# A change to a kernel

A Trainium2 kernel in raw Bass. Each change is traced through the code before it is run; then its result is given, and at the end why.

## The inputs

From the reference program:

~~~python
D_MODEL = 1024
BATCH = 1
SEQ = 256
DEPTH = 2
DEC_BATCH = 1
DEC_SEQ = 512
PAST_LEN = 128
N_MEM = 256
HY_WIDTH = 512
HY_CONV = 3
HY_EMB = 33
HY_BANDS = (HY_EMB - 1) // 2
HY_ORDER = 64
HY_DECAY_TARGET = 1e-2
HY_FAST_PCT = 0.3
HY_SLOW_PCT = 1.5
SSM_WIDTH = 512
SSM_HEAD_DIM = 64
SSM_HEADS = SSM_WIDTH // SSM_HEAD_DIM
SSM_GROUPS = 2
SSM_STATE = 128
SSM_CONV = 5
SSM_CHUNK = 128
BC_WIDTH = SSM_GROUPS * SSM_STATE
XBC_WIDTH = SSM_WIDTH + 2 * BC_WIDTH
MIX_WIDTH = HY_WIDTH + SSM_WIDTH
IN_WIDTH = 3 * HY_WIDTH + SSM_WIDTH + XBC_WIDTH + 2 * SSM_HEADS
XA_HEADS = 4
XA_HEAD_DIM = D_MODEL // XA_HEADS
D_FF = 4 * D_MODEL
EPS = 1e-5
kernel_name = "hyena_ssd_parallel_encoder"
f32 = jnp.float32
~~~

The reference program's inputs, by name, type and shape:

~~~text
x_prompt: float32 [1, 256, 1024]
x_sample: float32 [1, 512, 1024]
mem_prompt: float32 [1, 256, 1024]
mem_sample: float32 [1, 256, 1024]
norm_mix: float32 [2, 1024]
w_in: float32 [2, 1024, 3088]
hy_conv_w: float32 [2, 3, 1536]
hy_conv_b: float32 [2, 1536]
hy_fw1: float32 [2, 33, 64]
hy_fb1: float32 [2, 64]
hy_fw2: float32 [2, 64, 64]
hy_fb2: float32 [2, 64]
hy_fw3: float32 [2, 64, 1024]
hy_fb3: float32 [2, 1024]
hy_sin_freq: float32 [2, 64]
hy_bias: float32 [2, 512]
hy_norm: float32 [2, 512]
ssm_conv_w: float32 [2, 5, 1024]
ssm_conv_b: float32 [2, 1024]
ssm_dt_bias: float32 [2, 2, 8]
ssm_A_log: float32 [2, 2, 8]
ssm_D: float32 [2, 8]
ssm_norm: float32 [2, 512]
w_out: float32 [2, 1024, 1024]
norm_xattn: float32 [2, 1024]
norm_mem: float32 [2, 1024]
w_q: float32 [2, 1024, 1024]
w_kv: float32 [2, 1024, 2048]
w_o: float32 [2, 1024, 1024]
norm_mlp: float32 [2, 1024]
w_up: float32 [2, 1024, 4096]
w_down: float32 [2, 4096, 1024]
norm_final: float32 [1024]
~~~

## The kernel

This version passes the check below. Parts that the changes do not touch are left out, as marked.

~~~python
from contextlib import ExitStack
import numpy as np
import concourse.bass as bass
from concourse import mybir
F32 = mybir.dt.float32
F32R = mybir.dt.float32r
ALU = mybir.AluOpType
ACT = mybir.ActivationFunctionType
AX = mybir.AxisListType
P = 128
DEPTH = 2
D = 1024
KT = D // P
LP, LS = 256, 512
T = LP + LS
TT = T // P
# ... lines 17 to 24 left out
QUARTERS = 4
EPS = 1e-5
# ... lines 27 to 31 left out
C_IN, C_GATE, C_OUT, C_V0, C_K, C_V1, C_O, C_MLP = 0, 20, 24, 32, 36, 44, 48, 56
QUERY = 8
FAST = QUARTERS
CH = C_MLP + 16 * QUARTERS - 8 * FAST
STREAM = CH + QUERY + 8 * FAST
Q_LOADS = C_O // 2
IN_RAW = (QUERY // 2, QUERY // 4)
MLP_LOADS = tuple(C_MLP // 2 + n for n in IN_RAW)
LOADS = tuple(CH // 2 + 2 * FAST + n for n in IN_RAW)
AHEAD = 2
# ... lines 42 to 47 stand in the diff
PAR = {}
for _name, _n in (("g_next", 8), ("g_xa", 8), ("g_mem", 8), ("g_mlp", 8), ("hcw", 36), ("hcb", 12),
                  ("scw", 40), ("scb", 8), ("hbias", 4), ("hnorm", 4), ("snorm", 4), ("fb1", 1),
                  ("fb2", 1), ("freq", 1), ("dtb", 16), ("alog", 16), ("D", 8), ("fw1", 64), ("fw2", 64),
                  ("wdt", 128), ("g_mix", 8)):
    PAR[_name] = _off
    _off += _n
NPAR = _off
CONST = {n: i * P for i, n in enumerate(("ident", "upper", "lower", "maskf", "maskb", "ones"))}
# ... lines 57 to 74 left out
        self.eng, self.sem, self.base, self.n = eng, sem, 0, 0
    def link(self, ins):
        ins.then_inc(self.sem, 1)
        self.n += 1
        self.eng.wait_ge(self.sem, self.base + self.n)
SCRATCH = 4096
def build_trunk(nc, xT, memT, wstream, dft, fw3, params, consts, yT):
    ctx = ExitStack()
    with ctx:
        def sem(name):
            return ctx.enter_context(nc.semaphore(name))
        oF = SCRATCH + 128
        BASE = oF + 12288
        TB = 4 * KT * T
        oX, oA, oB = BASE, BASE + TB, BASE + 3 * TB
# ... lines 90 to 93 left out
        def place(name, shape, off, dt=F32):
            return nc.alloc_sbuf_tensor_at(name, shape, dt, offset=off)
# ... lines 96 to 102 left out
        X = place("X", [P, KT, T], oX)
        A_hi, A_lo = place("A_hi", [P, KT, T], oA, F32R), place("A_lo", [P, KT, T], oA + TB, F32R)
        B_hi, B_lo = place("B_hi", [P, KT, T], oB, F32R), place("B_lo", [P, KT, T], oB + TB, F32R)
        raw = place("raw", [P, AHEAD, D], oRAW)
        whi, wlo = place("whi", [P, 2, D], oHI, F32R), place("wlo", [P, 2, D], oLO, F32R)
# ... lines 108 to 110 left out
        rbc = small("rbc", [P, T])
        acc = small("acc", [P, T + 6])
        sq = small("sq", [P, T + 6])
        rmem_bc = small("rmem_bc", [P, M2])
        stat = small("stat", [P, 4, 8])
        rcol, rmem = small("rcol", [P, 8]), small("rmem", [P, 4])
# ... lines 117 to 120 left out
        oE = (at[0] + 255) // 256 * 256
# ... lines 122 to 158 left out
        dtf = place("dtf", [P, T], oB)
        cbs = sq[:, 0:256].rearrange("p (a b) -> p a b", a=2)
        dtw = place("dtw", [P, 4, 96], oB + 3072)
        dte = dtw[:, 1, :]
        m_hi, m_lo = place("m_hi", [P, KT, M2], oE, F32R), place("m_lo", [P, KT, M2], oE + 16384, F32R)
        mraw = place("mraw", [P, 2, M2], oE + 32768)
        kf = place("kf", [P, KT, M2], oA)
        vt = place("vt", [P, 4, D], oA + 16384)
        qfa = place("qfa", [P, 6, T], oE + 12288)
        qfb = place("qfb", [P, T], oA + 45056)
        prob = [place(f"prob{i}", [P, TT, NMEM], oA + 32768 + 6144 * i) for i in range(2)]
        probT = [place(f"probT{i}", [P, 2, T], oE + 32768 + 6144 * i) for i in range(2)]
        q_last = place("q_last", [P, T], oF)
# ... lines 172 to 178 stand in the diff
        q_prompt = place("q_prompt", [P, 4, LP // 2], oE + 4096)
        itab = place("itab", [P, 3, D], oB + 24576)
        yf = place("yf", [P, 4, T], oB + 36864)
        def combo(i):
            o = oA + 12288 * i if i < 4 else oE + 12288 * (i - 4)
            return tuple(place(f"mlp_{n}{i}", [P, 4, HALF_T], o + 6144 * j, F32R) for j, n in enumerate(("hi", "lo")))
        def query_combo(i, o):
            return tuple(place(f"q_{n}{i}", [P, 4, HALF_T], o + 6144 * j, F32R) for j, n in enumerate(("hi", "lo")))
        Q11, Q21, Q22, QT1, QT2, QT3, QT4 = q_combos = [query_combo(i, o) for i, o in enumerate(
            (oA + 32768, oB, oB + 12288, oE + 32768, oB + 24576, oB + 36864, oE))]
        q_quads = [[place(f"q_quad{i}", [P, HALF_T], o + 6144 + 4608) for i, o in enumerate(
            (oA + 32768, oE + 32768, oB, oB + 12288))], [place(f"q_quad{4 + i}", [P, HALF_T], oE + 16384 * (i // 2) + 1536 * (i % 2)) for i in range(4)]]
        spare = place("spare", [P, 512], oE + 30720)
# ... lines 192 to 232 left out
        G = [ctx.enter_context(nc.psum_tensor(f"G{i}", [P, 1024], F32)) for i in range(2)]
        M = [ctx.enter_context(nc.psum_tensor(f"M{i}", [P, 1024], F32)) for i in range(2)]
        PS, OUT_BANKS = (G[0], G[1], M[0]), (0, 1, 2, 1, 0, 1, 0, 1)
        MB = [M[0][:, 0:512], M[0][:, 512:1024], M[1][:, 0:512], M[1][:, 512:1024]]
        GB = [G[0][:, 0:512], G[0][:, 512:1024], G[1][:, 0:512], G[1][:, 512:1024]]
        def c_(name, a=0, b=P):
            o = CONST[name]
            return cst[:, o + a:o + b]
        def par_(name, i=0, n=1, rows=P):
            o = PAR[name] + i
            return par[0:rows, o:o + n]
        ident = c_("ident")
# ... lines 245 to 247 left out
        raw_in = [sem(f"raw_in{i}") for i in range(AHEAD)]
        ring_in = [sem(f"ring_in{i}") for i in range(2)]
        mem_in = [sem(f"mem_in{i}") for i in range(2)]
        fw3_in, out_done = sem("fw3_in"), sem("out_done")
        hi_done, neg_done, chunk_used = sem("hi_done"), sem("neg_done"), sem("chunk_used")
        half_used = sem("half_used")
        lo_in = [[sem(f"lo_in{s}_{h}") for h in range(2)] for s in range(2)]
        lo_first = sem("first_low_parts")
        psum_free = sem("psum_free")
        v_step = sem("vector_step")
        g_hi = sem("xg_hi")
        sq_done, acc_step = sem("square_done"), sem("acc_step")
        xg_mix = sem("xg_mix")
        st_sum, st_var, st_std, st_rc, st_bc, st_rbc = (sem(n) for n in (
# ... lines 262 to 283 left out
            "ssd_products", "cb_copied", "ssd_exp", "ssd_weights", "ssd_diag"))
        ssd_yf, xw_r, st_mm, h_up, off_mm, off_f, off_add = (sem(n) for n in (
            "ssd_diag_taken", "xw_ready", "state_product", "state_updated", "off_product", "off_taken", "off_added"))
        yg_r, yg_s, ys_v, ys_q, ys_r, ys_n, ys_t, ys_c, ys_hi = (sem(n) for n in (
            "gated_ready", "gated_square", "ssm_var", "ssm_std", "ssm_rcol", "ssm_scaled", "ssm_turned", "ssm_copied", "ssm_hi"))
        m_hid, m_lod = sem("mem_hi_done"), sem("mem_lo_done")
        v_ev = sem("v_evacuated")
        sc_mm, sc_max, p_exp, p_nrm, p_t, p_tc, o_mm, o_hi, o_lo = (sem(n) for n in (
            "scores", "score_max", "prob_exp", "prob_ready", "prob_turned", "prob_copied", "o_product", "o_hi", "o_ready"))
        out_r = sem("out_ready")
        c_src, c_hi, c_lo = sem("combination_ready"), sem("combination_hi"), sem("combination_lo")
        raw_b_in = [sem(f"raw_b_in{i}") for i in range(2)]
        u_mm, u_hi, u_dlo = (sem(n) for n in ("fast_product", "fast_hi", "fast_lo"))
        u_neg = [sem(f"fast_neg{i}") for i in range(3)]
        u_lo = [sem(f"fast_low_in{i}") for i in range(3)]
        u_s = sem("weight_sums")
        u_p1, u_p5, u_v, u_u1, u_c = sem("p1_copied"), sem("p5_copied"), sem("p5_p7_added"), sem("p1_p6_added"), sem("fast_sum")
        u_c11, u_sq, u_h, u_hh, u_hl = (sem(n) for n in ("c11_relu", "c11_square", "fast_hidden", "fast_hidden_hi", "fast_hidden_lo"))
        q_lo, q_ev = sem("query_weight_lo"), sem("query_evacuated")
        NORMS, ROOTS, COLS = 5, 4, 3
        def sc_bank(h, t):
            return (MB if h else GB)[t // 2][:, (t % 2) * 256:(t % 2) * 256 + 256]
        def gate_bank(t):
            return GB[t] if t < 4 else MB[t - 2]
        def tr_bank(i):
            return (GB[0], GB[1], MB[3])[i]
# ... lines 310 to 315 left out
        Z_BANKS = ((GB[2], GB[3]), (GB[0], GB[1]))
        Z_PAIRS = [G[i][:, :].rearrange("p (a b) -> p a b", a=2) for i in (1, 0)]
        INV_SAMPLE = MB
        INV_PROMPT = [GB[2 + j // 2][:, (j % 2) * 256:(j % 2) * 256 + 256] for j in range(4)]
        Y_BANKS = (MB[2], MB[3])
        B_BANKS = (MB[0], MB[1], MB[0])
        def ring_value(L, n):
# ... lines 323 to 328 stand in the diff
            g0 = CONST["g_first"]
            sp.dma_start(raw[:, 0, :], wstream[0]).then_inc(raw_in[0], 16)
            sp.dma_start(cst[:, g0:g0 + KT], consts[:, g0:g0 + KT]).then_inc(s_gain, 16)
            for k in range(KT):
                sp.dma_start(X[:, k, :], xT[k * P:(k + 1) * P, :]).then_inc(x_in[k], 16)
            sp.dma_start(raw[:, 1, :], wstream[1]).then_inc(raw_in[1], 16)
            sp.dma_start(cst[:, 0:g0], consts[:, 0:g0]).then_inc(s_cst, 16)
# ... lines 336 to 338 left out
            def chunks(L, first, number, skipped=0):
                with sp.Fori(0, number // AHEAD) as i:
                    for s in range(AHEAD):
                        c = i * AHEAD + (first + s)
                        sp.wait_ge(hi_done, c * 2 + (L * CH * 2 + 2))
                        sp.dma_start(raw[:, s, :], wstream[c + (L * STREAM + skipped + AHEAD)]).then_inc(raw_in[s], 16)
            for L in range(DEPTH):
                sp.dma_start(ring[0:33, 0, 0:T], dft[N_FEAT][0:33, 0:T]).then_inc(ring_in[0], 16)
                chunks(L, 0, C_GATE + 2)
                sp.wait_ge(psum_free, L * TILES + 20 + 2)
                sp.dma_start(fw3_fwd, fw3[L][0:66, 0:HY]).then_inc(fw3_in, 16)
                sp.dma_start(fw3_bwd, fw3[L][0:66, HY:D]).then_inc(fw3_in, 16)
                sp.dma_start(acc[64:66, 0:T], dft[N_FEAT][64:66, 0:T]).then_inc(fw3_in, 16)
                for k in range(2):
                    c, w = L * CH + C_GATE + 2 + k, L * STREAM + C_GATE + 2 + k
                    if k == 1:
                        sp.wait_ge(chunk_used, L * CH + (C_GATE + 2))
                        for n in range(3):
                            sp.dma_start(win[:, n, :], dft[N_WIN + n]).then_inc(win_in, 16)
                    sp.wait_ge(hi_done, c * 2 + 2)
                    sp.dma_start(raw[:, k, :], wstream[w + AHEAD]).then_inc(raw_in[k], 16)
# ... lines 360 to 369 left out
                for k in range(KT):
                    c = L * CH + C_OUT + k
                    sp.wait_ge(hi_done, c * 2 + 2)
                    sp.dma_start(raw[:, k % AHEAD, :], wstream[L * STREAM + C_OUT + k + AHEAD]).then_inc(raw_in[k % AHEAD], 16)
# ... lines 374 to 384 left out
                def query_raw(p, row, freed):
                    sp.wait_ge(q_lo, freed)
                    sp.dma_start(raw[:, row, :], wstream[first + 2 * p + row]).then_inc(raw_in[row], 16)
                sp.wait_ge(psum_free, L * TILES + T_O + 2)
                sp.wait_ge(chunk_used, L * CH + C_O)
# ... lines 390 to 399 left out
                for q in range(QUARTERS):
# ... lines 401 to 413 left out
                    pair(2, raw, raw_in)
                    pair(3, raw_b, raw_b_in)
                    pair(4, raw, raw_in)
                    for m in range(6 if L == DEPTH - 1 and q == QUARTERS - 1 else 8):
                        c = L * CH + C_MLP + 8 * q + m
                        sp.wait_ge(hi_done, c * 2 + 2)
                        sp.dma_start(raw[:, m % 2, :], wstream[w + 8 + m + AHEAD]).then_inc(raw_in[m % 2], 16)
# ... lines 421 to 430 stand in the diff
                for h in range(2):
# ... lines 432 to 437 stand in the diff
                for c in range(0 if L else AHEAD, C_MLP):
                    low_halves(L, c)
                for q in range(QUARTERS):
                    U, w = (L * FAST + q) * 4, L * STREAM + QUERY + C_MLP + 16 * q
                    def pair_low(p, i):
                        row, col = ((0, 0), (0, 1), (1, 1))[i]
# ... lines 444 to 452 left out
        def _(act):
            def split(s, c, halves=(0, 1)):
                for h in halves:
                    part = slice(h * 512, (h + 1) * 512)
                    act.wait_ge((half_used, chunk_used)[h], c + 1)
                    act.activation(wlo[:, s, part], raw[:, s, part], ACT.Copy, scale=-1.0).then_inc(neg_done, 1)
                    act.activation(whi[:, s, part], raw[:, s, part], ACT.Copy).then_inc(hi_done, 1)
            def high_part(L, c, halves=(0, 1)):
                s = (c + 2) % AHEAD
                load = (c + 2) // AHEAD + (IN_RAW[s] if c + 2 >= C_O else 0)
                act.wait_ge(raw_in[s], 16 * (L * LOADS[s] + load + 1))
                split(s, L * CH + c, halves)
            def gained(m, ready, dst_hi, gain, sq_n, square_first=False):
                act.wait_ge(*ready)
                if not square_first:
                    act.activation(dst_hi[:, m, :], X[:, m, :], ACT.Copy, scale=gain).then_inc(g_hi, 1)
                act.wait_ge(acc_step, sq_n + 1)
                act.activation(sq[:, 0:T], X[:, m, :], ACT.Square).then_inc(sq_done, 1)
                if square_first:
                    act.activation(dst_hi[:, m, :], X[:, m, :], ACT.Copy, scale=gain).then_inc(g_hi, 1)
            def std(value, cols=TT, load=False):
                if load:
                    act.preload_act_table(ACT.Sqrt)
                act.wait_ge(st_var, value)
                act.activation(stat[:, 1, 0:cols], stat[:, 0, 0:cols], ACT.Sqrt).then_inc(st_std, 1)
            def root(value):
                act.wait_ge(st_sum, value)
                act.activation(rbc[:, :], M[1][:, 256:1024], ACT.Sqrt, bias=c_("eps", 0, 1),
                               scale=1.0 / D).then_inc(st_std, 1)
            def first_chunk(s):
                act.wait_ge(raw_in[s], 16)
                for h in range(2):
                    part = slice(h * 512, (h + 1) * 512)
                    act.activation(whi[:, s, part], raw[:, s, part], ACT.Copy).then_inc(hi_done, 1)
            first_chunk(0)
            act.wait_ge(s_gain, 16)
            for m in range(KT):
                act.wait_ge(x_in[m], 16)
                act.activation(A_hi[:, m, :], X[:, m, :], ACT.Copy, scale=c_("g_first", m, m + 1)).then_inc(g_hi, 1)
            first_chunk(1)
            for m in range(KT):
                act.activation(x_sq[:, m, :], X[:, m, :], ACT.Square).then_inc(pre_sq, 1)
            for L in range(DEPTH):
                act.wait_ge(s_par, L * 16 + 16)
                act.activation(negA[:, :], par_("alog", 0, 16), ACT.Exp).then_inc(wdt_h, 1)
                for j in range(20):
# ... lines 499 to 514 left out
                    if j == 2:
                        act.wait_ge(f_arg, L * 2 + 1)
                        act.activation(acc[0:64, 0:T], acc[0:64, 0:T], ACT.Sin).then_inc(f_sin, 1)
# ... lines 518 to 686 left out
                for m in range(16):
# ... lines 688 to 703 left out
                    if m in (3, 15):
# ... lines 705 to 708 left out
                        for t in range(4):
                            act.activation(vt[:, t, h * 512:(h + 1) * 512], MB[t], ACT.Copy,
                                           scale=rmem[:, t:t + 1]).then_inc(v_ev, 1)
                def exps(h):
                    for i in range(3):
# ... lines 714 to 716 left out
                        for t in (2 * i, 2 * i + 1):
                            act.activation(prob[h % 2][:, t, :], sc_bank(h, t), ACT.Exp, bias=stat[:, 2, t:t + 1],
                                           scale=1.0 / 16.0, accum_out=stat[:, 3, t:t + 1]).then_inc(p_exp, 1)
                for i in range(28):
                    p, n = divmod(i, 7)
                    bank = (GB, MB)[p % 2]
# ... lines 723 to 765 left out
                def pair_neg(q, p, i):
# ... lines 767 to 769 left out
                    act.activation(w_low[i][:, :], quad(p, row, col), ACT.Copy, scale=-1.0).then_inc(u_neg[i], 1)
                def weight_high(q, j):
# ... lines 772 to 780 left out
                    act.activation(whi[:, s, part], src, ACT.Copy).then_inc(u_hi, 1)
                def square(m):
                    act.wait_ge(psum_free, L * TILES + (T_O + m + 3))
                    act.wait_ge(acc_step, L * 24 + (8 + m) + 1)
                    act.activation(sq[:, 0:T], X[:, m, :], ACT.Square).then_inc(sq_done, 1)
# ... lines 786 to 792 left out
                act.wait_ge(half_used, L * CH + C_O + 7)
# ... lines 794 to 796 left out
                act.wait_ge(chunk_used, L * CH + C_O + 7)
                weight_high(0, 1)
                pair_neg(0, 0, 2)
                act.wait_ge(half_used, L * CH + C_O + 8)
                weight_high(0, 2)
                act.wait_ge(chunk_used, L * CH + C_O + 8)
# ... lines 803 to 805 left out
                def fast_up(q):
                    U0 = (L * FAST + q) * 4
                    for i in range(28):
                        U, n = U0 + i // 7, i % 7
                        bank = (GB, MB)[i // 7 % 2]
# ... lines 811 to 813 left out
                        else:
                            s, part = part_of(i)
                            if i % 2 == 0:
                                act.wait_ge(raw_in[s], 16 * (L * LOADS[s] + MLP_LOADS[s] + 6 * q + 2 + 1))
                            act.activation(wlo[:, s, part], raw[:, s, part], ACT.Copy, scale=-1.0).then_inc(neg_done, 1)
                            act.activation(whi[:, s, part], raw[:, s, part], ACT.Copy).then_inc(hi_done, 1)
                        if n in (0, 5, 6) and i < 21:
                            pair_neg(q, i // 7 + 1, n // 3 if n < 6 else 2)
                        if n == 0:
                            act.wait_ge(u_c, 3 * U + 1)
                            act.activation(p_one, bank[0][:, 0:HALF_T], ACT.Copy).then_inc(u_p1, 1)
                        if n == 1:
                            act.activation(p_five, bank[1][:, 0:HALF_T], ACT.Copy).then_inc(u_p5, 1)
                        if n == 4:
                            act.activation(h_buf[1], bank[0][:, 0:HALF_T], ACT.Relu).then_inc(u_c11, 1)
                            act.wait_ge(u_c11, U + 4 * (L + 1) + 1)
                            act.activation(h_buf[1], h_buf[1], ACT.Square).then_inc(u_sq, 1)
                            act.wait_ge(u_sq, U + 1)
                        if n >= 3:
                            k, half, buf, ready = ((1, 1, 0, 1), (0, 0, 1, None), (0, 1, 0, 2), (1, 0, 1, 3))[n - 3]
                            if ready is not None:
# ... lines 835 to 853 stand in the diff
                            gained(m, (psum_free, L * TILES + (TILES - 8 + m + 3)), A_hi, par_("g_next", m), L * 24 + (16 + m), True)
                        if m < 6 or last:
                            first = MLP_LOADS[s] + 6 * q + 2
                            act.wait_ge(raw_in[s], 16 * (L * LOADS[s] + first + (m + 2) // 2 + 1))
                            split(s, c + m, (1,) if last and m == 7 else (0, 1))
                        else:
                            for i in ((0, 1), (2,))[m - 6]:
                                pair_neg(q + 1, 0, i)
                            for h in range(2):
                                act.wait_ge((half_used, chunk_used)[h], c + m + 1)
                                weight_high(q + 1, 2 * s + h)
                        if last and m < 7:
# ... lines 866 to 873 stand in the diff
            if n:
                pe.wait_ge(cb_c, L * 12 + n)
                pe.wait_ge(ssd_e, L * 24 + 2 * n)
            else:
                pe.wait_ge(wide_r, L * 2 + 2)
                pe.wait_ge(tab_r, L * 3 + 3)
                pe.wait_ge(x_c, L * 9 + 6)
# ... lines 881 to 913 left out
        def _(pe):
            mm, turn = pe.matmul, pe.transpose
# ... lines 916 to 919 left out
            def half_in(c, s, h):
                pe.wait_ge(hi_done, c * 2 + (h + 1))
                if isinstance(c, int) and c < AHEAD:
                    pe.wait_ge(lo_first, 2 * s + h + 1)
                else:
                    pe.wait_ge(lo_in[s][h], c * 8 - 8 * s)
            def tile(c, slot, t, tp, src, ready=None, hook=None, cols=HALVES, ks=(0, KT), hook_at=None, aside=False, only=None):
                if ks[0] == 0:
                    pe.wait_ge(psum_free, t + 1)
                for k in range(*ks):
# ... lines 930 to 933 left out
                    if ready is not None and ready[0] is u_hl:
                        pe.wait_ge(u_hl, ready[1] + k // 2 * 4 + 3 + k % 2)
                    elif ready is not None:
                        pe.wait_ge(ready[0], ready[1] + (k + 1))
                    w_hi, w_lo = (w[:, slot, k * P:(k + 1) * P] for w in (whi, wlo))
                    if aside:
                        w_hi, w_lo = (w[:, k * P:(k + 1) * P] for w in (wxh, wxl))
# ... lines 941 to 955 left out
            def stat_sum(cols=TT, squares=acc, bank=MB[0]):
                for t in range(cols):
                    last = mm(bank[:, t:t + 1], squares[:, t * P:(t + 1) * P], c_("ones", 0, 1), start=True, stop=True)
                last.then_inc(st_sum, 1)
# ... lines 960 to 963 left out
            def stat_bcast(value, r, cols=TT, dst=M[1][:, 256:1024]):
                pe.wait_ge(st_rc, value)
                for t in range(cols):
                    last = mm(dst[:, t * P:(t + 1) * P], r[:, t:t + 1].to_broadcast([P, P]), ident,
                              start=True, stop=True)
                last.then_inc(st_bc, 1)
            for L in range(DEPTH):
# ... lines 971 to 1242 left out
                out_tile(0, (4, 8), (y_rdy, L * 8), only="low")
                out_tile(1, (4, 8), only="low")
# ... lines 1245 to 1279 left out
                for j in range(28):
                    p, n = divmod(j, 7)
                    Q, V, bank = L * 4 + p, L * 20 + p, (GB, MB)[p % 2]
# ... lines 1283 to 1297 left out
                    for k in range(4):
                        w = part.start + k * P
                        w_hi, w_lo = whi[:, s, w:w + P], wlo[:, s, w:w + P]
# ... lines 1301 to 1352 left out
                def mlp_sum():
                    pe.wait_ge(acc_step, L * 24 + 17)
                    pe.wait_ge(u_c, L * FAST * 12 + 13)
                    stat_rows()
                def down(q):
                    for m in range(8):
                        tile(L * CH + C_MLP + 8 * q + m, m % 2, L * TILES + T_MLP + 8 * q + m, m % 2, xb,
                             (u_hl, 16 * (L * FAST + q)) if m == 0 else None, mlp_sum if q == 0 and m == 0 else None, hook_at=(6,))
                def fast_up(q):
                    U0 = (L * FAST + q) * 4
                    for p in range(4):
                        U, bank = U0 + p, (GB, MB)[p % 2]
                        V = U + 4 * (L + 1)
                        for n, (src, b) in enumerate(((B11, 0), (T1, 1), (T3, 3), (T2, 2), (B21, 0), (B22, 1), (T4, 3))):
                            j = 7 * p + n
                            s, part = part_of(j)
                            if p == 0 and n == 0:
                                pe.wait_ge(psum_free, L * TILES + T_MLP + 8 * q + 1)
                                pe.wait_ge(c_lo, L * 56 + 28 + 21)
                            if p == 0 and n == 2:
                                pe.wait_ge(psum_free, L * TILES + T_MLP + 8 * q + 2)
# ... lines 1374 to 1382 left out
                            out = bank[b][:, 0:HALF_T]
                            for k in range(4):
                                if q == 0 and p == 0 and k == 3:
                                    pe.wait_ge(c_lo, L * 56 + 28 + 21 + n + 1)
                                w = part.start + k * P
                                w_hi, w_lo = whi[:, s, w:w + P], wlo[:, s, w:w + P]
                                if n in (0, 4, 6):
                                    w_lo = w_low[n // 3][:, k * P:(k + 1) * P]
                                mm(out, w_hi, src[0][:, k, :], start=(n < 4 and k == 0), stop=False, skip_group_check=n > 3)
                                mm(out, w_hi, src[1][:, k, :], start=False, stop=False, skip_group_check=n > 3)
                                last = mm(out, w_lo, src[0][:, k, :], start=False, stop=(k == 3), skip_group_check=n > 3)
# ... lines 1394 to 1407 stand in the diff
            link = ch.link
            tt, ts, stt = dve.tensor_tensor, dve.tensor_scalar, dve.scalar_tensor_tensor
            def f(ap):
                return ap.bitcast(F32)
            def variance(value, cols=TT, scale=1.0 / D, bank=MB[0]):
                dve.wait_ge(st_sum, value)
                ts(stat[:, 0, 0:cols], bank[:, 0:cols], scale, EPS, ALU.mult, ALU.add).then_inc(st_var, 1)
            def over_root(n, spreads):
                dve.wait_ge(st_std, n)
                dve.reciprocal(rbc[:, :], rbc[:, :]).then_inc(st_rbc, 1)
                dve.wait_ge(st_rbc, spreads)
            def one_over(root, value, r, cols=TT):
                dve.wait_ge(st_std, root)
                dve.reciprocal(r[:, 0:cols], stat[:, 1, 0:cols]).then_inc(st_rc, 1)
                dve.wait_ge(st_rc, value)
# ... lines 1423 to 1425 left out
            def add_square(n, m):
                dve.wait_ge(sq_done, n + 1)
                if m == 0:
                    dve.tensor_copy(acc[:, 0:T], sq[:, 0:T]).then_inc(acc_step, 1)
                else:
                    tt(acc[:, 0:T], acc[:, 0:T], sq[:, 0:T], ALU.add).then_inc(acc_step, 1)
                dve.wait_ge(acc_step, n + 2)
            def residual(c, t, tp, m, scaled=False, dst=None, gain=None, ready=None, n_hi=None, n_sq=None, square_first=False):
                dve.wait_ge(chunk_used, c + 1)
                dve.wait_ge(psum_free, t + 2)
                out = PS[tp][:, AT:AT + T]
                if scaled:
                    link(tt(scaled_out[:, :], out, rbc[:, :], ALU.mult))
                    out = scaled_out[:, :]
                tt(X[:, m, :], X[:, m, :], out, ALU.add).then_inc(psum_free, 1)
                if dst is None:
                    return
                dve.wait_ge(psum_free, t + 3)
                if square_first:
                    add_square(n_sq, m)
                dve.wait_ge(g_hi, n_hi + 1)
                stt(out=dst[1][:, m, :], in0=X[:, m, :], scalar=gain, in1=f(dst[0][:, m, :]),
                    op0=ALU.mult, op1=ALU.subtract).then_inc(ready, 1)
                if not square_first:
                    add_square(n_sq, m)
            dve.memset(stat[:, 0, :], 0.0).then_inc(psum_free, 1)
            dve.memset(stat[:, 1, :], 0.0).then_inc(psum_free, 1)
            dve.memset(stat[:, 2, :], 0.0).then_inc(u_c, 1)
            dve.memset(wdt2[:, :, 1, :], 0.0).then_inc(wdt_z, 1)
            dve.wait_ge(psum_free, 2)
            def first_low(s):
                for h in range(2):
                    part = slice(h * 512, (h + 1) * 512)
                    dve.wait_ge(hi_done, 2 * s + h + 1)
                    tt(wlo[:, s, part], raw[:, s, part], f(whi[:, s, part]), ALU.subtract).then_inc(lo_first, 1)
# ... lines 1461 to 1466 left out
            for m in range(1, KT):
# ... lines 1468 to 1471 left out
                else:
                    ins.then_inc(acc_step, 1)
                    dve.wait_ge(acc_step, 1)
            dve.wait_ge(s_cst, 32)
            for L in range(DEPTH):
                dve.wait_ge(s_par, L * 16 + 16)
                dve.wait_ge(wdt_h, L + 1)
                tt(wdt2[:, :, 0, :], par_("wdt", 0, 128).rearrange("p (k c) -> p k c", k=KT),
                   par_("g_mix", 0, KT).rearrange("p (k c) -> p k c", c=1).to_broadcast([P, KT, 16]), ALU.mult).then_inc(wdt_l, 1)
# ... lines 1481 to 1484 left out
                def conv(j, i, taps, w, bias, dst, unpadded=None):
                    dve.wait_ge(chunk_used, L * CH + (j + 1))
# ... lines 1487 to 1812 left out
                def query_low(j):
                    p, n = divmod(j, 7)
                    Q, V = L * 4 + p, L * 20 + p
# ... lines 1816 to 1873 left out
                for i in range(28):
                    p, n = divmod(i, 7)
                    V, bank = L * 20 + p, (GB, MB)[p % 2]
# ... lines 1877 to 1931 left out
                def weight_low(q, j):
                    U, (p, n) = (L * FAST + q) * 4, divmod(j, 7)
                    V = U + 4 * (L + 1) + p
# ... lines 1935 to 1945 left out
                    if n in (1, 2, 3, 5):
                        dve.wait_ge(u_hi, 7 * V + n + 1)
                        src = a21 if n == 1 else a11
                        tt(wlo[:, s, part], src, f(whi[:, s, part]), ALU.subtract).then_inc(u_dlo, 1)
# ... lines 1950 to 1955 left out
                for m in range(KT):
# ... lines 1957 to 1960 left out
                    dve.wait_ge(psum_free, L * TILES + (T_O + m + 3))
# ... lines 1962 to 1966 left out
                def fast_up(q):
                    U0 = (L * FAST + q) * 4
                    for i in range(28):
                        U, n = U0 + i // 7, i % 7
                        V = U + 4 * (L + 1)
                        bank = (GB, MB)[i // 7 % 2]
                        def hidden(h):
                            dve.wait_ge(u_c, 3 * U + h + 1)
                            buf = h_buf[h // 3]
                            stt(out=buf, in0=buf, scalar=0.0, in1=buf, op0=ALU.max, op1=ALU.mult).then_inc(u_h, 1)
                        def hidden_low(k, half, buf, order):
                            dve.wait_ge(u_hh, 4 * U + order + 1)
                            where = (slice(None), 2 * (i // 7) + k, slice(half * HALF_T, (half + 1) * HALF_T))
                            tt(B_lo[where], h_buf[buf], f(B_hi[where]), ALU.subtract).then_inc(u_hl, 1)
                        if n in (2, 3, 5, 6):
                            dve.wait_ge(u_mm, 7 * (U0 + 4 * (L + 1)) + i + 1)
                        if n == 2:
                            dve.wait_ge(u_p5, V + 1)
                            tt(v_sum, p_five, bank[3][:, 0:HALF_T], ALU.add).then_inc(u_v, 1)
                        if n == 3:
                            tt(p_one, p_one, bank[2][:, 0:HALF_T], ALU.add).then_inc(u_u1, 1)
                            dve.wait_ge(u_u1, V + 1)
                            if U:
                                dve.wait_ge(u_hl, 4 * U - 1)
                            tt(h_buf[0], p_one, v_sum, ALU.add).then_inc(u_c, 1)
                            hidden(1)
                        if n == 5:
                            dve.wait_ge(u_hl, 4 * U + 1)
                            tt(h_buf[0], p_one, bank[1][:, 0:HALF_T], ALU.add).then_inc(u_c, 1)
                            hidden(2)
                        if n == 6:
                            dve.wait_ge(u_hl, 4 * U + 2)
                            tt(h_buf[1], p_one, bank[3][:, 0:HALF_T], ALU.add).then_inc(u_c, 1)
# ... lines 2000 to 2004 left out
                def correction():
                    dve.wait_ge(st_sum, L * NORMS + 5)
                    link(ts(scaled_out[:, :], M[1][:, 256:1024], 1.0 / D, EPS, ALU.mult, ALU.add))
                    link(tt(scaled_out[:, :], scaled_out[:, :], rbc[:, :], ALU.mult))
                    link(tt(scaled_out[:, :], scaled_out[:, :], rbc[:, :], ALU.mult))
                    link(dve.reciprocal(rbc[:, :], scaled_out[:, :]))
                def mlp_down(q):
                    c, t = L * CH + C_MLP + 8 * q, L * TILES + T_MLP + 8 * q
                    if q == 0:
                        correction()
                    for m in range(8):
                        if q < QUARTERS - 1 and m == 6:
                            weight_low(q + 1, 0)
# ... lines 2018 to 2047 stand in the diff
def rows_of(w):
    return w.reshape(4, 2, P, 512).transpose(0, 2, 1, 3).reshape(4, P, D)
def weight_stream(i):
    out = []
    for n in range(DEPTH):
        w_in, w_kv, up, down = i["w_in"][n], i["w_kv"][n], i["w_up"][n], i["w_down"][n]
# ... lines 2054 to 2058 left out
        out += list(rows_of(w_kv[:, D:D + 512])) + list(tiles_of(w_kv[:, 0:D])) + list(rows_of(w_kv[:, D + 512:]))
# ... lines 2060 to 2149 left out
def dft_stream():
# ... lines 2151 to 2154 left out
    for length, t0 in ((LP, 0), (LS, 2)):
# ... lines 2156 to 2164 left out
        low, high = np.log(1e-2) / 1.5, np.log(1e-2) / 0.3
# ... lines 2166 to 2215 left out
def kernel(**inputs):
# ... lines 2217 to 2230 left out
    yT = nc.dram_tensor("yT", (D, T), F32, kind="ExternalOutput").ap()
# ... lines 2232 to 2235 left out
~~~

## The check

Each version is built for the chip and then run in the instruction-level simulator with its race detector on. The run must end, and the outputs must be finite and agree with the reference within bounds. A version can fail by a data race, a semaphore race, a deadlock, NaN or inf, wrong values, a read of memory that it has not written, or a refusal by the build. The simulator fills memory that was never written with NaN and refuses most reads of bytes that still belong to an earlier tile.

## Change 1, to the kernel above

~~~diff
--- before.py
+++ after.py
@@ -42,6 +42,11 @@
 T_IN, T_OUT, T_K, T_O, T_MLP = 0, 20, 28, 36, 44
 TILES = T_MLP + 64 - 8 * FAST
 HALF_T = T // 2
+LATER = (T // 3, T)
+FIRST = (0, T // 3)
+PARTS = [(m, LATER) for m in range(KT)] + [(m, FIRST) for m in range(KT)]
+LAST_DOWN = (DEPTH - 1) * CH + C_MLP + 8 * (QUARTERS - 1)
+END_X, END_SQ, END_ACC = DEPTH * TILES - 6, DEPTH * 24 - 8, DEPTH * 24 - 7
 N_FEAT, N_WIN, N_FWD, N_INV = 0, 1, 4, 8
 DFT = N_INV + 3
 _off = 0
@@ -172,7 +177,9 @@
         p_one, p_five = (place(n, [P, HALF_T], oF + 4096 + 1536 * i)[:, :] for i, n in enumerate(("p_one", "p_five")))
         b12, b12_b11 = (place(n, [P, HALF_T], oF + 7168 + 1536 * i)[:, :] for i, n in enumerate(("b12", "b12_b11")))
         scaled_out = place("scaled_out", [P, T], oF + 7168)
-        outs = place("outs", [P, KT, T], oB)
+        outs = place("outs", [P, KT, T], oE)
+        end_hi = [place(f"end_hi{i}", [P, D], oA + 8192 * i, F32R) for i in range(KT - AHEAD)]
+        end_lo = [place(f"end_lo{i}", [P, D], oA + 8192 * i + 4096, F32R) for i in range(KT - AHEAD)]
         mem_sq, mem_acc = rbc[:, 0:M2], rmem_bc[:, :]
         x_sq = place("x_sq", [P, KT, T], oB)
         q_sample = place("q_sample", [P, 4, LS // 2], oE)
@@ -323,6 +330,10 @@
             if n == N_FEAT:
                 return L * 48 + 16
             return L * (48 if n % 2 == 0 else 32) + 16 * ((n - N_FWD) // 2 + (2 if n % 2 == 0 else 1))
+        def end_bank(i):
+            return GB[(2, 0, 3, 1)[i % 4]][:, 0:512 if i < KT else T // 3]
+        def end_spread(part):
+            return MB[2] if part is LATER else MB[0][:, 0:T // 3]
         block = ctx.enter_context(nc.Block())
         @block.sync
         def _(sp):
@@ -421,10 +432,10 @@
                 if L < DEPTH - 1:
                     sp.wait_ge(xg_mix, L * KT + 2 * KT)
                     sp.dma_start(par[:, :], params[L + 1]).then_inc(s_par, 16)
-            for k in range(KT):
-                sp.wait_ge(out_r, k + 1)
-                sp.dma_start(yT[k * P:(k + 1) * P, :], outs[:, k, :]).then_inc(out_done, 16)
-            sp.wait_ge(out_done, KT * 16)
+            for i, (k, (a, b)) in enumerate(PARTS):
+                sp.wait_ge(out_r, i + 1)
+                sp.dma_start(yT[k * P:(k + 1) * P, a:b], outs[:, k, a:b]).then_inc(out_done, 16)
+            sp.wait_ge(out_done, 2 * KT * 16)
         @block.gpsimd
         def _(pool):
             def low_halves(L, c):
@@ -432,6 +443,8 @@
                     part = slice(h * 512, (h + 1) * 512)
                     pool.wait_ge(neg_done, 2 * (L * CH + c - AHEAD) + h + 1)
                     low = wxl[:, part] if c == C_OUT + 2 else wlo[:, c % 2, part]
+                    if L * CH + c >= LAST_DOWN + AHEAD:
+                        low = end_lo[L * CH + c - LAST_DOWN - AHEAD][:, part]
                     pool.dma_start(low, wstream[stream(L, c)][:, part],
                                    accum_op=ALU.add).then_inc(lo_in[c % 2][h], 16)
             for L in range(DEPTH):
@@ -835,19 +848,38 @@
                                 act.wait_ge(u_h, 3 * U + ready)
                             act.activation(B_hi[:, 2 * (i // 7) + k, half * HALF_T:(half + 1) * HALF_T], h_buf[buf],
                                            ACT.Copy).then_inc(u_hh, 1)
+                def end_chunk(m):
+                    s = m % 2
+                    act.wait_ge(raw_in[s], 16 * (L * LOADS[s] + MLP_LOADS[s] + 6 * (QUARTERS - 1) + 2 + m // 2 + 1))
+                    for h in range(2):
+                        part = slice(h * 512, (h + 1) * 512)
+                        act.wait_ge((half_used, chunk_used)[h], LAST_DOWN + m - AHEAD + 1)
+                        act.activation(end_lo[m - AHEAD][:, part], raw[:, s, part], ACT.Copy, scale=-1.0).then_inc(neg_done, 1)
+                        act.activation(end_hi[m - AHEAD][:, part], raw[:, s, part], ACT.Copy).then_inc(hi_done, 1)
+                def end_square(i):
+                    m, (a, b) = PARTS[i]
+                    act.wait_ge(psum_free, END_X + i + 1)
+                    if i:
+                        act.wait_ge(acc_step, END_ACC + i)
+                    act.activation(sq[:, a:b], X[:, m, a:b], ACT.Square).then_inc(sq_done, 1)
+                def end_root(n, t0, t1):
+                    act.wait_ge(st_var, DEPTH * COLS + n)
+                    act.activation(stat[:, 1, t0:t1], stat[:, 0, t0:t1], ACT.Sqrt).then_inc(st_std, 1)
+                def mlp_end():
+                    for i in range(KT):
+                        if i < KT - AHEAD:
+                            end_chunk(i + AHEAD)
+                        end_square(i)
+                    end_square(KT)
+                    end_root(1, 2, TT)
+                    for i in range(KT + 1, 2 * KT):
+                        end_square(i)
+                    end_root(2, 0, 2)
                 def mlp_down(q):
                     c = L * CH + C_MLP + 8 * q
                     for m in range(8):
                         s = m % 2
                         last = q == QUARTERS - 1
-                        if last and L == DEPTH - 1:
-                            if m < 6:
-                                act.wait_ge(raw_in[s], 16 * (L * LOADS[s] + MLP_LOADS[s] + 6 * q + 2 + (m + 2) // 2 + 1))
-                                split(s, c + m)
-                            act.wait_ge(psum_free, L * TILES + (TILES - 8 + m + 3))
-                            act.wait_ge(acc_step, L * 24 + (16 + m) + 1)
-                            act.activation(sq[:, 0:T], X[:, m, :], ACT.Square).then_inc(sq_done, 1)
-                            continue
                         if last and m == 7:
                             act.wait_ge(raw_in[s], 16 * (L * LOADS[s] + MLP_LOADS[s] + 6 * q + 2 + (m + 2) // 2 + 1))
                             split(s, c + m, (0,))
@@ -866,8 +898,10 @@
                             gained(m, (psum_free, L * TILES + (TILES - 8 + m + 3)), A_hi, par_("g_next", m), L * 24 + (16 + m))
                 for q in range(QUARTERS):
                     fast_up(q)
-                    mlp_down(q)
-            std(DEPTH * COLS + 1)
+                    if L == DEPTH - 1 and q == QUARTERS - 1:
+                        mlp_end()
+                    else:
+                        mlp_down(q)
         def blocks(pe, L, n):
             t, g = n // 2, n % 2
             tk = slice(t * P, (t + 1) * P)
@@ -1394,14 +1428,54 @@
                             last.then_inc(u_mm, 1)
                     pe.wait_ge(u_c11, U0 + 4 * (L + 1) + 3)
                     pe.wait_ge(u_c, 3 * U0 + 10)
+                def end_sums(bank, squares, t0, t1):
+                    for t in range(t0, t1):
+                        last = mm(bank[:, t:t + 1], squares[:, t * P:(t + 1) * P], c_("ones", 0, 1), start=True, stop=True)
+                    last.then_inc(st_sum, 1)
+                def end_bcast(n, part):
+                    pe.wait_ge(st_rc, DEPTH * COLS + n)
+                    for j, t in enumerate(range(part[0] // P, part[1] // P)):
+                        last = mm(end_spread(part)[:, j * P:(j + 1) * P], rcol[:, t:t + 1].to_broadcast([P, P]), ident,
+                                  start=True, stop=True)
+                    last.then_inc(st_bc, 1)
+                def end_part(i):
+                    m, (a, b) = PARTS[i]
+                    c = LAST_DOWN + m
+                    if i >= 4:
+                        pe.wait_ge(psum_free, END_X + i - 3)
+                    for k in range(KT):
+                        if k in (0, 4) and i < KT:
+                            half_in(c, m % 2, k // 4)
+                        if i == 0:
+                            pe.wait_ge(u_hl, 16 * (L * FAST + QUARTERS - 1) + k // 2 * 4 + 3 + k % 2)
+                        if (i, k) == (KT + 1, 4):
+                            pe.wait_ge(acc_step, END_ACC + KT)
+                            end_sums(MB[0], acc, 2, TT)
+                        if (i, k) == (KT + 2, 4):
+                            end_bcast(1, LATER)
+                        if (i, k) == (2 * KT - 1, 6):
+                            pe.wait_ge(acc_step, END_ACC + 2 * KT - 1)
+                            end_sums(MB[1], acc, 0, 2)
+                        if m < AHEAD:
+                            w_hi, w_lo = (w[:, m, k * P:(k + 1) * P] for w in (whi, wlo))
+                        else:
+                            w_hi, w_lo = (w[m - AHEAD][:, k * P:(k + 1) * P] for w in (end_hi, end_lo))
+                        mm(end_bank(i), w_hi, B_hi[:, k, a:b], start=(k == 0), stop=False)
+                        mm(end_bank(i), w_hi, B_lo[:, k, a:b], start=False, stop=False)
+                        last = mm(end_bank(i), w_lo, B_hi[:, k, a:b], start=False, stop=(k == KT - 1))
+                        if k == 3 and i < KT:
+                            last.then_inc(half_used, 1)
+                    last.then_inc(chunk_used, 1)
                 for q in range(QUARTERS):
                     fast_up(q)
-                    down(q)
-            pe.wait_ge(acc_step, DEPTH * 24)
-            stat_sum()
-            pe.wait_ge(sq_done, DEPTH * 24)
-            stat_sum(TT, sq, MB[1])
-            stat_bcast(DEPTH * COLS + 1, rcol)
+                    if L < DEPTH - 1 or q < QUARTERS - 1:
+                        down(q)
+                if L == DEPTH - 1:
+                    for i in range(2 * KT):
+                        end_part(i)
+                    pe.wait_ge(sq_done, END_SQ + 2 * KT)
+                    end_sums(MB[3], sq, 0, 2)
+                    end_bcast(2, FIRST)
         @block.vector
         def _(dve):
             ch = Chain(dve, v_step)
@@ -2018,30 +2092,69 @@
                         if q < QUARTERS - 1 and m == 7:
                             weight_low(q + 1, 1)
                             weight_low(q + 1, 2)
-                        if q == QUARTERS - 1 and L == DEPTH - 1:
-                            residual(c + m, t + m, m % 2, m, True)
-                            if m < KT - 1:
-                                add_square(L * 24 + 16 + m, m)
-                        elif q == QUARTERS - 1:
+                        if q == QUARTERS - 1:
                             residual(c + m, t + m, m % 2, m, True, xa, par_("g_next", m), xg_mix,
                                      L * 8 + (8 + m), L * 24 + (16 + m), m == 7)
                         else:
                             residual(c + m, t + m, m % 2, m, True)
                     if q < QUARTERS - 1:
                         weight_low(q + 1, 3)
+                def end_add(i):
+                    m, (a, b) = PARTS[i]
+                    dve.wait_ge(chunk_used, LAST_DOWN + i + 1)
+                    if i:
+                        dve.wait_ge(psum_free, END_X + i)
+                    link(tt(scaled_out[:, a:b], end_bank(i), rbc[:, a:b], ALU.mult))
+                    tt(X[:, m, a:b], X[:, m, a:b], scaled_out[:, a:b], ALU.add).then_inc(psum_free, 1)
+                def end_squares(i):
+                    m, (a, b) = PARTS[i]
+                    dve.wait_ge(sq_done, END_SQ + i + 1)
+                    if m == 0:
+                        dve.tensor_copy(acc[:, a:b], sq[:, a:b]).then_inc(acc_step, 1)
+                    else:
+                        tt(acc[:, a:b], acc[:, a:b], sq[:, a:b], ALU.add).then_inc(acc_step, 1)
+                    dve.wait_ge(acc_step, END_ACC + i + 1)
+                def end_over(n, t0, t1):
+                    dve.wait_ge(st_std, DEPTH * ROOTS + n)
+                    dve.reciprocal(rcol[:, t0:t1], stat[:, 1, t0:t1]).then_inc(st_rc, 1)
+                def out_part(i):
+                    k, (a, b) = PARTS[i]
+                    stt(out=outs[:, k, a:b], in0=X[:, k, a:b], scalar=par_("g_next", k), in1=end_spread(PARTS[i][1]),
+                        op0=ALU.mult, op1=ALU.mult).then_inc(out_r, 1)
+                def mlp_end():
+                    for i in range(KT):
+                        end_add(i)
+                        end_squares(i)
+                    outs_beside = {3: (0,), 4: (1, 2), 5: (3, 4), 6: (5, 6), 7: ()}
+                    for m in range(KT):
+                        end_add(KT + m)
+                        if m == 3:
+                            dve.wait_ge(st_bc, DEPTH * COLS + 1)
+                        for k in outs_beside.get(m, ()):
+                            out_part(k)
+                        if m == 1:
+                            dve.wait_ge(st_sum, DEPTH * NORMS + 1)
+                            ts(stat[:, 0, 2:TT], MB[0][:, 2:TT], 1.0 / D, EPS, ALU.mult, ALU.add).then_inc(st_var, 1)
+                        if m < KT - 1:
+                            end_squares(KT + m)
+                        if m == 1:
+                            end_over(1, 2, TT)
+                    out_part(KT - 1)
+                    dve.wait_ge(st_sum, DEPTH * NORMS + 2)
+                    link(ts(stat[:, 2, 0:2], MB[1][:, 0:2], 1.0 / D, EPS, ALU.mult, ALU.add))
+                    dve.wait_ge(st_sum, DEPTH * NORMS + 3)
+                    stt(out=stat[:, 0, 0:2], in0=MB[3][:, 0:2], scalar=1.0 / D, in1=stat[:, 2, 0:2],
+                        op0=ALU.mult, op1=ALU.add).then_inc(st_var, 1)
+                    end_over(2, 0, 2)
+                    dve.wait_ge(st_bc, DEPTH * COLS + 2)
+                    for i in range(KT, 2 * KT):
+                        out_part(i)
                 for q in range(QUARTERS):
                     fast_up(q)
-                    mlp_down(q)
-            dve.wait_ge(st_sum, DEPTH * NORMS + 1)
-            link(ts(stat[:, 2, 0:TT], MB[0][:, 0:TT], 1.0 / D, EPS, ALU.mult, ALU.add))
-            dve.wait_ge(st_sum, DEPTH * NORMS + 2)
-            stt(out=stat[:, 0, 0:TT], in0=MB[1][:, 0:TT], scalar=1.0 / D, in1=stat[:, 2, 0:TT],
-                op0=ALU.mult, op1=ALU.add).then_inc(st_var, 1)
-            one_over(DEPTH * ROOTS + 1, DEPTH * COLS + 1, rcol)
-            dve.wait_ge(st_bc, DEPTH * COLS + 1)
-            for k in range(KT):
-                stt(out=outs[:, k, :], in0=X[:, k, :], scalar=par_("g_next", k), in1=M[1][:, 256:1024],
-                    op0=ALU.mult, op1=ALU.mult).then_inc(out_r, 1)
+                    if L == DEPTH - 1 and q == QUARTERS - 1:
+                        mlp_end()
+                    else:
+                        mlp_down(q)
 def tiles_of(w):
     k, m = w.shape
     return w.reshape(k // P, P, m // P, P).transpose(2, 1, 0, 3).reshape(m // P, P, k)
~~~

### Trace

1. The hunks in order.
 - Constants: `LATER=(256,768)`, `FIRST=(0,256)`, 16 `PARTS`. CH=56+64-32=88, TILES=44+64-32=76, so LAST_DOWN=88+56+24=168, END_X=146, END_SQ=40, END_ACC=41.
 - Buffers: `outs` moves from oB to oE. `end_hi`/`end_lo` (six each, 4096 B) lie over A.
 - `end_bank` rotates GB[2],GB[0],GB[3],GB[1]. `end_spread` uses MB[2] or MB[0].
 - SP: 16 stores gated by `out_r`. Pool: low parts go to `end_lo` from chunk 170.
 - ACT: `end_chunk`, `end_square`, `end_root`, `mlp_end`. The last-layer branch and `std` are removed.
 - PE: `end_sums`, `end_bcast`, `end_part`. The last `down(3)` and the tail are replaced.
 - DVE: `end_add`, `end_squares`, `end_over`, `out_part`, `mlp_end`.

2. Base values. `psum_free` starts with 2 memsets and gains one per tile; 76+44+24=144 tiles come before the last quarter, giving 146=END_X. Squares before: 24+16=40=END_SQ. `add_square(n)` ends at n+2, so after n=39 `acc_step` is 41=END_ACC. `chunk_used` and `half_used` stand at 168. All four constants agree.

3. Does A still hold live data when `end_chunk` writes it? `combo(0..3)` fill oA to oA+49152. Six pairs of 8192 B are 49152 B, so they end exactly at oB. `end_chunk(2)` waits `half_used` 168+2-2+1=169, which comes from `end_part(0)` at k=3. That matmul follows every `fast_up(3)` matmul on PE, and the Trainium skill's TensorE page says matmuls complete in program order. The combinations are dead by then. The second half waits `chunk_used` 169, later still. Closed.

4. Chunk counters. `end_chunk(m)` repeats the removed `split(s, c+m-2)`: `raw_in` waits with m//2+1, and both halves increment `neg_done` then `hi_done`. SP's six raw loads wait `hi_done` c*2+2, for c=168..173, and get it. Pool's `neg_done` wait 2*(c-2)+h+1 is unchanged; c=170 gives index 0, c=175 gives index 5. Can two low DMAs on `lo_in[s][h]` fill one wait? Chunk 172's DMA needs `neg_done` behind `half_used` 171, which PE sends after part 2, where it already waited for chunk 170's low half. The second half similarly follows `chunk_used` 171. The counts do not mix; half_in(168,0,0) waits 1344=84*16. Closed.

5. Weights reused in the second pass. Parts 8 and 9 read `whi`/`wlo` slots 0 and 1; `end_chunk` never writes those slots, and `weight_high` is not called after `fast_up(3)`. Parts 10 to 15 read `end_hi[0..5]`, already waited for in parts 2 to 7 by the same PE stream. Closed.

6. GB banks at the start. `fast_up` with p=2 reads GB. PE ends it by waiting `u_c11` for three relus and `u_c` 3*U0+10, which is the initial increment plus nine, so all nine sums of p=0..2 are done. Tile residuals before that were covered by `psum_free` 146 at p=0,n=2. `end_part(0)` into GB[2] therefore meets no reader. The p=3 readers use MB, other banks.

7. Rotation. Part 4 waits `psum_free` 147, from `end_add(0)`; part 7 waits 150, from `end_add(3)`; part 15 waits 158, from `end_add(11)`. `end_add` increments after the linked PSUM multiply, so the bank is free. Two neighbouring parts never share a bank, so PE writes and DVE reads stay apart.

8. MB banks. Does `end_sums(MB[0], acc, 2, 6)` at part 9 meet a p=3 reader? Part 0, k=7 waits `u_hl` 16*7+12+3+1=128, the last hidden low part. It follows on DVE all sums and the hidden stages that consumed ACT's relu. MB[0..3] are free. MB[2] takes 4*128=512 columns at part 10, MB[1] the sums at part 15, MB[3] the last sums. FIRST goes to MB[0][:,0:256] after `st_rc` 8, which follows DVE's read of MB[0][:,2:6]. No bank is shared at one time. The new matmuls open in banks other than the part's open group, so `start=True` clears nothing needed.

9. Squares, first trips. `end_add(0)` waits `chunk_used` 169 and gives 147. ACT `end_square(0)` waits 147, giving `sq_done` 41. DVE waits 41 and copies acc[:,256:768], giving 42. `end_square(1)` waits 148 and `acc_step` 42. Middle: `end_square(8)` waits 155 and 49, and DVE copies acc[:,0:256] since m=0. Last: `end_square(15)` waits 162 and 56; `end_squares(14)` gives 41+15=56. The old readers of `acc` were closed by `correction` waiting `st_sum`.

10. Could ACT's order deadlock with PE? PE part 6 needs `end_add(2)`, behind `end_squares(1)`, behind `end_square(1)`, behind `end_chunk(3)`, which needs `chunk_used` 170. Part 1 gave that. `end_chunk(7)` needs 174, from part 5, and it precedes only `end_square(5)`. Part 7 itself needs `end_add(3)`, hence `end_square(2)`, after `end_chunk(4)`. No cycle.

11. LATER statistics. PE at (9,4) waits `acc_step` 49, independent of part 9, then `st_sum` becomes 11. DVE at m=1: `end_add(9)`, wait 11, `st_var` 7. ACT's `end_root(1,2,6)` waits 7 after `end_square(8)`, then `end_square(9)` feeds `end_squares(9)`; `end_over` waits `st_std` 9. PE at (10,4) waits `st_rc` 7, needing nothing past part 9. `st_bc` 7 is awaited at m=3. Closed.

12. FIRST statistics. (15,6) waits 56, from part 14's work. `st_sum` 12 covers fourteen-th minus none: correction, `acc` covers FIRST squares 8 to 14, seven of them. The eighth remains in `sq`, summed into MB[3] after `sq_done` 56, `st_sum` 13. DVE adds both with the scale 1/D and one EPS. `st_var` 8, `st_std` 10, `st_rc` 8 and `st_bc` 8 follow in turn. LATER's `acc` has all eight squares, as `end_squares(7)` is not skipped.

13. `outs` at oE takes 24576 B, inside the 36864 B that combos 4 to 6 already fill, so live `whi`, `raw` and smalls cannot be there. All those combos are dead before part 0. Leaving oB keeps `outs` clear of B_hi/B_lo, which PE still reads. DVE calls `out_part` 0; 1,2; 3,4; 5,6; 7; then 8 to 15, matching SP's order. X columns 256:768 are final after `end_add(7)`, and later adds touch 0:256. `PARTS[i][1]` is the same object as `LATER`, so the `is` test selects MB[2]. The final `out_done` wait is 256=16*16.

14. Operands. `out_part` has one PSUM tensor input, and `end_add`'s multiply has one; the MB[3] `stt` pairs PSUM with SBUF, linked first. `end_add(0)` drops the `psum_free` 146 wait, yet DVE already waited `u_mm` values behind PE's wait for 146, so old `scaled_out` reads and X writes are ordered. The placements of `h_buf` and `w_low` are left out; their readers end before `u_hl` 128.

15. Weighing: no fault is found. The riskiest new access is ACT writing `end_lo`/`end_hi` over the combinations in A, closed by `act.wait_ge((half_used, chunk_used)[h], LAST_DOWN + m - AHEAD + 1)`. The forecast is a pass.

Verdict before the run: it passes the check (chance of passing: 88 in 100).

### Result

The version passed the check. It also gave the right result on a Trainium2 chip.

## Why change 1 passed

A near version failed with a semaphore race:

~~~text
SemaphoreRace: Pool (I-1791) increments semaphore 125:lo_in0_0 from 1344 to 1360 and is not ordered after PE (I-19314)'s wait for it >= 1344, which can be met by Pool (I-1783) (incremented it to 1344) and also by this update: on hardware the wait may pass after either.
~~~

From that version to this one (the hunks that bear on the fault; 4 others are left out):

~~~diff
--- before.py
+++ after.py
@@ -855,4 +854,5 @@
                     for h in range(2):
                         part = slice(h * 512, (h + 1) * 512)
+                        act.wait_ge((half_used, chunk_used)[h], LAST_DOWN + m - AHEAD + 1)
                         act.activation(end_lo[m - AHEAD][:, part], raw[:, s, part], ACT.Copy, scale=-1.0).then_inc(neg_done, 1)
                         act.activation(end_hi[m - AHEAD][:, part], raw[:, s, part], ACT.Copy).then_inc(hi_done, 1)
@@ -1466,5 +1464,7 @@
                         mm(end_bank(i), w_hi, B_lo[:, k, a:b], start=False, stop=False)
                         last = mm(end_bank(i), w_lo, B_hi[:, k, a:b], start=False, stop=(k == KT - 1))
-                    last.then_inc(part_mm, 1)
+                        if k == 3 and i < KT:
+                            last.then_inc(half_used, 1)
+                    last.then_inc(chunk_used, 1)
                 for q in range(QUARTERS):
                     fast_up(q)
~~~

The easiest place to break was `lo_in[0][0]`, which counts the low-part DMAs of chunks 168 and 170 alike. `half_in(168, 0, 0)` waits for 168*8 = 1344. Chunk 170's DMA lifts the same semaphore to 1360. Pool issues that DMA once `neg_done` counts `end_chunk(2)`'s negation. The line `act.wait_ge((half_used, chunk_used)[h], LAST_DOWN + m - AHEAD + 1)` holds the negation until `half_used` is 169. PE raises `half_used` to 169 at k=3 of `end_part(0)`, after its wait for 1344. The second half is held in the same way by `chunk_used` 169.

The near version had neither that wait nor PE's two increments. Nothing in the printed lines then held ACT's negation of chunk 170 behind PE's wait, so Pool's update to 1360 was not ordered after that wait. The message names exactly that: 1344 to 1360, against a wait for >= 1344. PE (I-19314) is likely `half_in(168, 0, 0)`. Separate `end_lo` buffers keep the data apart, not the count.

The deciding rule is the one behind the message: a later increment must be ordered after a wait that it could also meet, or after the increments that this wait counted. The Trainium skill's DMA page supports it: with two DMAs in flight on one semaphore, increments of the later one can fill the earlier wait.

The trace in hindsight. Step 4 decided it, with step 3's 169. It tested whether two low DMAs can fill one wait and closed that through `half_used` and `chunk_used`, the near version's fault. Its "which PE sends after part 2" is inexact: `half_used` 171 comes at k=3 of part 2, but the first-half wait for chunk 170 is at k=0, so the order holds. Step 10 is false in "it precedes only `end_square(5)`": `end_chunk(7)` also stands before `end_square(6)` to `end_square(15)` in ACT's order. The conclusion stands, because 174 comes from part 5. Step 13's "combos 4 to 6 already fill" rests on a combination count in left-out lines. Step 14 leaves the places of `h_buf` and `w_low` open, and step 3 does not check them either. The pass in the simulator and the right result on the chip settle these doubts for this build.

To carry over. When a change gives reused slots their own buffers but leaves their DMAs on a shared semaphore, check that each later DMA's trigger still follows the consumer's wait for the earlier count, or the increments that this wait counted. A wait that looks like mere buffer protection may be what orders the counts.
